# A change to a kernel

A Trainium2 kernel in Tile for eight cores. Each change is traced through the code before it is run; then its result is given, and at the end why.

## The inputs

From the reference program:

~~~python
D_MODEL = 1024
BATCH = 1
SEQ = 256
DEPTH = 2
HG_HEADS = 4
HG_DK = 64
HG_DV = 64
HG_CHUNK = 64
MLA_HEADS = 4
MLA_Q_RANK = 256
MLA_KV_RANK = 128
MLA_NOPE = 64
MLA_ROPE = 32
MLA_V = 64
MLA_QK = MLA_NOPE + MLA_ROPE
ROPE_BASE = 10000.0
CONV_CH = 256
CONV_K = 31
SB_HEADS = 4
SB_HEAD_DIM = 64
N_BRANCH = 4
BRANCH_W = 256
D_FF = 2816
FFN_CONV_K = 3
ATTN_BLOCK = 128
EPS = 1e-6
IN_COLS = (HG_HEADS * HG_DK, HG_HEADS * HG_DK, HG_HEADS * HG_DV, HG_HEADS * HG_DV,
           MLA_Q_RANK, MLA_KV_RANK, MLA_ROPE,
           2 * CONV_CH,
           SB_HEADS * SB_HEAD_DIM, SB_HEADS * SB_HEAD_DIM, SB_HEADS * SB_HEAD_DIM,
           N_BRANCH * D_MODEL)
D_IN = 4 * 256 + 256 + 128 + 32 + 512 + 3 * 256 + 4 * 1024
kernel_name = "hybrid_gated_parallel_mixer_block"
F32 = jnp.float32
_drawn_inputs = setup_float32
def setup_float32(seed: int = 0) -> dict:
    key = jax.random.key(0)
    ks = jax.random.split(key, 24)
    def nrm(k, shape, scale):
        return jax.random.normal(k, shape, F32) * scale
    def gain(k, shape):
        return 1.0 + 0.1 * jax.random.normal(k, shape, F32)
    res_scale = (2.0 * DEPTH) ** -0.5
    L = DEPTH
    return {
        "x": nrm(ks[0], (BATCH, SEQ, D_MODEL), 1.0),
        "g_mix": gain(ks[1], (L, D_MODEL)),
        "w_in": nrm(ks[2], (L, D_MODEL, D_IN), D_MODEL ** -0.5),
        "lb_logits": nrm(ks[3], (L, HG_HEADS * HG_DK), 0.5),
        "g_hg_out": gain(ks[4], (L, HG_DV)),
        "g_q_lat": gain(ks[5], (L, MLA_Q_RANK)),
        "w_uq": nrm(ks[6], (L, MLA_Q_RANK, MLA_HEADS * MLA_QK), MLA_Q_RANK ** -0.5),
        "g_kv_lat": gain(ks[7], (L, MLA_KV_RANK)),
        "w_ukv": nrm(ks[8], (L, MLA_KV_RANK, MLA_HEADS * (MLA_NOPE + MLA_V)), MLA_KV_RANK ** -0.5),
        "g_qk_q": gain(ks[9], (L, MLA_QK)),
        "g_qk_k": gain(ks[10], (L, MLA_QK)),
        "conv_w": nrm(ks[11], (L, CONV_K, CONV_CH), CONV_K ** -0.5),
        "conv_b": nrm(ks[12], (L, CONV_CH), 0.02),
        "conv_ln_g": gain(ks[13], (L, CONV_CH)),
        "conv_ln_b": nrm(ks[14], (L, CONV_CH), 0.02),
        "w_branch": nrm(ks[15], (L, N_BRANCH, BRANCH_W, D_MODEL), BRANCH_W ** -0.5),
        "w_out": nrm(ks[16], (L, D_MODEL, D_MODEL), D_MODEL ** -0.5 * res_scale),
        "g_ffn": gain(ks[17], (L, D_MODEL)),
        "w_up": nrm(ks[18], (L, D_MODEL, 2 * D_FF), D_MODEL ** -0.5),
        "ffn_conv_w": nrm(ks[19], (L, FFN_CONV_K, 2 * D_FF), FFN_CONV_K ** -0.5),
        "ffn_conv_b": nrm(ks[20], (L, 2 * D_FF), 0.02),
        "w_down": nrm(ks[21], (L, D_FF, D_MODEL), D_FF ** -0.5 * res_scale),
    }
def setup_float32(seed=0):
    import zlib
    import numpy as np
    out = dict(_drawn_inputs(seed))
    spreads = {}
    factors = {'lb_logits': 42.143,
     'g_q_lat': 7.816,
     'g_kv_lat': 4.979,
     'g_qk_q': 7.784,
     'g_qk_k': 7.972,
     'conv_b': 5.632,
     'conv_ln_b': 8.0,
     'ffn_conv_b': 5.069}
    for name, (base, spread) in spreads.items():
        noise = np.random.default_rng([zlib.crc32(name.encode()), seed]).standard_normal(out[name].shape)
        drawn = base * np.exp(spread * noise) if base else spread * noise
        out[name] = __import__('jax').numpy.asarray(drawn.astype(out[name].dtype))
    for name, factor in factors.items():
        out[name] = (out[name] * factor).astype(out[name].dtype)
    return out
def setup_inputs():
    return {k: jnp.asarray(v).astype(jnp.bfloat16) for k, v in setup_float32(0).items()}
~~~

## The kernel

This version passes the check below. Parts that the changes do not touch are left out, as marked.

~~~python
import contextlib
import ml_dtypes
import numpy as np
import concourse.bass as bass
import concourse.tile as tile
from concourse import mybir
BF = mybir.dt.bfloat16
F32 = mybir.dt.float32
F16 = mybir.dt.float16
ALU = mybir.AluOpType
ACT = mybir.ActivationFunctionType
AX = mybir.AxisListType
GROUPS = [list(range(8))]
EPS = 1e-6
S = 256
C_HQ, C_HF, C_HV, C_HG, C_CQ, C_CU, C_SQ, C_SK, C_SV, C_GL = 0, 256, 512, 768, 1024, 1440, 1952, 2208, 2464, 2720
FT = (128, 128, 96)
R96 = float(np.sqrt(96.0))
NH = 448 + 448 + 2
def input_shard_spec():
    return {}
def _tables():
# ... lines 23 to 34 left out
    for l in range(1, 8):
        H = 1 << (l - 1)
        low = [x for x in range(128) if (x // H) % 2 == 0]
        a = np.arange(64)
        same = (a[:, None] // H) == (a[None, :] // H)
# ... lines 40 to 46 left out
def kernel(tc, ins, outs):
# ... lines 48 to 52 left out
    SYNC = mybir.DependencyInfo(mybir.DependencyClass.Sync, mybir.DependencyReason.DATA)
    V, T_, Ac, G = nc.vector, nc.tensor, nc.scalar, nc.gpsimd
    MAN = {mybir.EngineType.PE, mybir.EngineType.DVE, mybir.EngineType.Activation, mybir.EngineType.Pool}
    def bc(ap, n, axis=1):
        sh = list(ap.shape)
        return ap.unsqueeze(axis).to_broadcast(sh[:axis] + [n] + sh[axis:])
    flat = lambda ap: ap.rearrange("p a b -> p (a b)")
# ... lines 60 to 65 left out
    ):
        cur = {}
        @contextlib.contextmanager
        def psum(name, a, m, t):
            with tc.psum_pool(name=name, bufs=1) as pool:
                old = dict(cur)
                cur.update(pool=pool, a=a, m=m, t=t)
                yield
                cur.update(old)
        def ps(shape, dt=F32, tag="a"):
            return cur["pool"].tile(shape, dt, tag=tag, bufs=cur[tag], name="ps_" + tag)
        def dep(d, other):
            tc.add_manual_dep(d.ins, other.ins.name, SYNC, reason="load order")
        chain = []
        def ld(out, in_, depth=3, hold=None):
            d = dma(out=out, in_=in_)
            if len(chain) >= depth:
                dep(d, chain[-depth])
            if hold is not None:
                dep(d, hold)
            chain.append(d)
            return d
        sd = nc.scalar.dma_start
        gd = nc.gpsimd.dma_start
        xtm = wk.tile([128, 2, 1024], BF, name="xtm")
        tI = wt.tile([128, 128], F32, name="tI")
        idf = tI[:]
        rowG = wt.tile([8, 128], BF, name="rowG")
        rowA = wt.tile([3, 128], BF, name="rowA")
        rowF = wt.tile([7, 2, 352], BF, name="rowF")
        fbg = wt.tile([1, 2, 352], BF, name="fbg")
        rowC = wt.tile([31, 2, 256], BF, name="rowC")
        rowL = wt.tile([6, 128], BF, name="rowL")
        rowQ = wt.tile([2, 128], BF, name="rowQ")
        rowK = wt.tile([2, 128], BF, name="rowK")
        onesb = wt.tile([128, 256], BF, name="onesb")
# ... lines 102 to 119 left out
        W = [dict(wp=wt.tile([128, 8, 512], BF, name=f"wp{l}")) for l in range(2)]
        def cols(l, c0, off, n, hold=None):
            d = dma(out=W[l]["wp"][:, :, c0:c0 + n], in_=win[l, :, bass.ds(off, n)].rearrange("(k p) c -> p k c", p=128))
            if hold is not None:
                dep(d, hold)
            return d
        def gate_tiles(l):
            w = W[l]
            w["gl"] = wt.tile([128, 8, 4, 128], BF, name=f"wgl{l}", tag="wgl")
            w["br"] = wt.tile([128, 8, 128], BF, name=f"wbr{l}", tag="wbr")
            w["out"] = wt.tile([128, 8, 128], BF, name=f"wout{l}", tag="wout")
        def load_gl(l, hold=None):
            for n in range(4):
                d = dma(out=W[l]["gl"][:, :, n, :], in_=win[l, :, bass.ds(pid * 128 + (C_GL + 1024 * n), 128)].rearrange("(k p) c -> p k c", p=128))
                if hold is not None:
                    dep(d, hold)
        def load_br(l):
            w = W[l]
            ld(w["br"][:], ins["w_branch"][l, :, :, bass.ds(pid * 128, 128)].rearrange("n (k p) c -> p (n k) c", p=128))
            ld(w["out"][:], ins["w_out"][l, :, bass.ds(pid * 128, 128)].rearrange("(k p) c -> p k c", p=128))
        def load_ffn(l):
            w = W[l]
            w["up"] = wt.tile([128, 8, 2, 352], BF, name=f"wup{l}", tag="wup")
            for h in range(2):
                for i in range(2):
                    ld(w["up"][:, 4 * i:4 * i + 4, h, :], ins["w_up"][l, 512 * i:512 * i + 512, bass.ds(pid * 352 + 2816 * h, 352)].rearrange("(k p) c -> p k c", p=128))
            w["dn"] = wt.tile([128, 3, 1024], BF, name=f"wdn{l}", tag="wdn")
            ld(w["dn"][:, 0:2, :], ins["w_down"][l, bass.ds(pid * 352, 256), :].rearrange("(k p) c -> p k c", p=128))
            ld(w["dn"][0:96, 2, :], ins["w_down"][l, bass.ds(pid * 352 + 256, 96), :])
        idb = wt.tile([128, 128], BF, name="idb")
        V.tensor_copy(idb[:], idf)
        onesf = wt.tile([128, 128], F32, name="onesf")
        V.memset(onesf[:], 1.0)
        idh = wt.tile([128, 128], F16, name="idh")
        G.tensor_copy(idh[:], idf)
        id2 = wt.tile([128, 128], F32, name="id2")
        G.tensor_scalar(id2[:], idf, 2.0, None, ALU.mult)
        powc = wt.tile([128, 8], F32, name="powc")
        G.memset(powc[:, 0:6], -0.5)
        G.memset(powc[:, 6:8], 0.5)
        xT = [ex.tile([128, 8, S], BF, name=f"xT{i}") for i in range(2)]
        ub = wt.tile([128, 6, 2 + S], BF, name="ub")
        G.memset(ub[:, :, 0:2], 0.0)
        rb = wt.tile([128, S], F32, name="rb")
        xown = wk.tile([128, 2, 128], BF, name="xown")
        def warm(n):
            pd = ps([128, S], F32, tag="t")
            for _ in range(n):
                T_.matmul(pd[:], onesb[:, 0:128], onesb[:], start=True, stop=True)
        colp = wt.tile([128, 8], F32, name="colp")
        ssx = wk.tile([128, 2], F32, name="ssx")
        junk = wk.tile([128, 1024], BF, name="junk")
        def x_prep():
            warm(10)
            ptc_ = ps([128, 8], BF, tag="t")
            T_.transpose(ptc_[:], rowG[:], idb[0:8, 0:8])
            V.tensor_copy(colp[:], ptc_[:])
            pts = [ps([128, 256], BF, tag=t) for t in "aamm"]
            for k in range(4):
                T_.transpose(pts[k][:, 0:128], xtm[:, 0, 128 * k:128 * k + 128], idb[:])
            for k in range(8):
                if k < 4:
                    pt = pts[k]
                else:
                    pt = ps([128, 256], BF, tag="aamm"[k - 4])
                    T_.transpose(pt[:, 0:128], xtm[:, 0, 128 * k:128 * k + 128], idb[:])
                T_.transpose(pt[:, 128:256], xtm[:, 1, 128 * k:128 * k + 128], idb[:])
                if k % 4 == 1:
                    Ac.activation(xT[0][:, k, :], pt[:], ACT.Copy, scale=colp[:, k:k + 1])
                else:
                    V.tensor_scalar(xT[0][:, k, :], pt[:], colp[:, k:k + 1], None, ALU.mult)
            for j in range(2):
                Ac.activation(junk[:], xtm[:, j, :], ACT.Square, accum_out=ssx[:, j:j + 1])
        def prep_ffn(l):
            w = W[l]
            pt = ps([128, 3, 8], BF, tag="t")
            for m in range(3):
                nc.tensor.transpose(pt[0:FT[m], m, 0:7], rowF[:, l, 128 * m:128 * m + FT[m]], idb[0:7, 0:7])
            fwf = wt.tile([128, 3, 7], F32, name=f"fwf{l}")
            nc.scalar.copy(fwf[:, 0:2, :], pt[:, 0:2, 0:7])
            nc.scalar.copy(fwf[0:96, 2, :], pt[0:96, 2, 0:7])
            w["fwf"] = fwf
        def prep_dg(l, eng):
            w = W[l]
            fwf = w["fwf"]
            dg = wt.tile([128, 3, 6, 128], BF, name=f"dg{l}")
            for m in range(3):
                n = FT[m]
                for i in range(6):
                    eng.tensor_scalar(dg[0:n, m, i, 0:n], idb[0:n, 0:n], fwf[0:n, m, i:i + 1], None, ALU.mult)
            w["dg"] = dg
        def keep_warm(rhs, ident, n):
            pd = ps([128, S], F32, tag="t")
            for _ in range(n):
                nc.tensor.matmul(pd[:], ident, rhs, start=True, stop=True)
        def allgather(dst, src, pattern="R p f -> S p R f", rearr=None):
            with tc.collective(replica_groups=GROUPS, shared_outs=[dst], sems=1) as cc:
                (recv,) = cc.sems
                if rearr:
                    inc = cc.remote_dma_broadcast_einops(dst, src, remote_sem=recv, rearrange=rearr)
                else:
                    inc = cc.remote_dma_broadcast_einops(dst, src, remote_sem=recv, repeat=pattern)
                cc.wait_inc(recv, inc, acquire=[dst])
        def send_x(pn, xold, g, dst, sname):
            gh = wk.tile([128, 1], F32, name="gh", bufs=2)
            nc.gpsimd.tensor_scalar(gh[:], g, 0.5, None, ALU.mult)
            xg = wk.tile([128, S], F32, name="xg", bufs=2)
            nc.gpsimd.tensor_scalar(xg[:], xold[:], g, None, ALU.mult)
            xs = ex.tile([128, S], BF, name="xs_" + sname)
            nc.vector.scalar_tensor_tensor(xs[:], pn[:], gh[:], xg[:], ALU.mult, ALU.add)
            x = wk.tile([128, S], F32, name="x_" + sname)
            nc.vector.scalar_tensor_tensor(x[:], pn[:], 0.5, xold[:], ALU.mult, ALU.add)
            sq = wk.tile([128, S], BF, name="xsq", bufs=2)
# ... lines 233 to 237 left out
            sss = ex.tile([128, 2], F32, name="sss_" + sname)
            nc.vector.tensor_copy(sss[:], pss[:])
            ssa = ex.tile([128, 8, 2], F32, name="ssa_" + sname)
# ... lines 241 to 247 left out
        def stats_a(sst):
            if len(sst.shape) == 3:
                ss = wk.tile([128, 2], F32, name="ss2", bufs=2)
                V.tensor_reduce(ss[:], sst.rearrange("p r f -> p f r"), AX.X, ALU.add)
                sst = ss[:]
            st = wk.tile([128, 2, 2], F32, name="stc", bufs=2)
            V.tensor_scalar(st[:, :, 1], sst, 1.0 / 1024, EPS, ALU.mult, ALU.add)
            i2 = G.tensor_tensor(st[:, :, 0], st[:, :, 1], powc[:, 0:2], ALU.pow)
            dgr = wk.tile([128, 2, 128], F32, name="dgr")
            return st, dgr, i2
        def stats_d(st, dgr):
            for j in range(2):
                V.tensor_scalar(dgr[:, j, :], idf, st[:, j, 0:1], None, ALU.mult)
        def stats_b(dgr):
            prb = ps([128, S], F32, tag="t")
            for j in range(2):
                T_.matmul(prb[:, 128 * j:128 * j + 128], onesf[:], dgr[:, j, :], start=True, stop=True)
            Ac.copy(rb[:], prb[:])
        def bload(name, l2, shape, dt=BF):
            t = wt.tile(shape, dt, name="p_" + name)
            gd(out=t[:], in_=l2)
            return t
        HALF = lambda h: slice(64 * h, 64 * h + 64)
        PER = [dict() for _ in range(4)]
        def cproj(dst, w, c0, X, k_list, first, last):
            for i, k in enumerate(k_list):
                T_.matmul(dst, w[:, k % 8, c0:c0 + 128], X(k), start=(first and i == 0), stop=(last and i == len(k_list) - 1))
        def arm_mla(l, X, sst, ys, gates, hold):
            P_ = PER[0]
# ... lines 277 to 280 left out
            if l == 0:
                P_["ukv"] = wt.tile([128, 2, 256], BF, name="wukv")
                uqx = P_["uq"] = wt.tile([128, 2, 2, 2, 128], BF, name="wuq")
                gkb = wt.tile([128, 2, 32], BF, name="gkb")
                gd(out=gkb[:], in_=ins["g_qk_k"][:, 64:96].partition_broadcast(128))
                P_["csk"] = wt.tile([128, 2, 64], F32, name="t_rope")
                P_["msk"] = wt.tile([128, 128], BF, name="t_mla")
                tq = wt.tile([128, S], F32, name="t_rq")
                dma(out=P_["ukv"][:, 0], in_=ins["w_ukv"][0, :, bass.ds(par * 256, 256)])
                def ld_uq(ll):
                    for m in range(2):
                        dma(out=uqx[:, ll, m, :, 0:96], in_=ins["w_uq"][ll, 128 * m:128 * m + 128, bass.ds(par * 192, 192)].rearrange("p (h c) -> p h c", h=2))
                ld_uq(0)
                dma(out=flat(P_["csk"][:]), in_=tabs[2][:, :])
                dma(out=tq[:], in_=tabs[4][:, :])
                dma(out=P_["msk"][:], in_=tabs[0][:, :])
                load_gl(0)
                dma(out=P_["ukv"][:, 1], in_=ins["w_ukv"][1, :, bass.ds(par * 256, 256)])
                ld_uq(1)
            msk, csk = P_["msk"], P_["csk"][:].rearrange("p j (a f) -> p j a f", a=2)
            v2 = lambda ap: ap.rearrange("p (a b) -> p a b", a=2)
            with tc.manual_schedule(engines=MAN), tc.sbuf_pool(name=f"mla{l}", bufs=1) as wk, psum(f"pmla{l}", 2, 2, 2):
                if l == 0:
                    x_prep()
                st, dgr, _ = stats_a(sst)
                v_ = st[:, :, 1]
                sm = wk.tile([128, 16], F32, name="m_sm")
                V.reciprocal(sm[:, 2:4], v_)
                V.tensor_scalar(sm[:, 12:14], v_, EPS, None, ALU.mult)
                V.tensor_scalar(sm[:, 8:10], v_, 96 * EPS * EPS, None, ALU.mult)
                pkv = ps([128, S], F32, tag="m")
                pkr = ps([128, 2, 32], F32, tag="m")
                pqs_ = [ps([128, S], F32, tag="a") for _ in range(2)]
                last = 15 if l == 0 else 7
                if l == 0:
                    xlo = wk.tile([128, 8, S], BF, name="xlo")
                xf_ = lambda k: X[:, k, :] if k < 8 else xlo[:, k - 8, :]
                def mkv(k):
                    T_.matmul(pkv[:], w[:, k % 8, 256:384], xf_(k), start=(k == 0), stop=(k == last))
                def mkr(k):
                    for j in range(2):
                        T_.matmul(pkr[:, j, :], xf_(k)[:, 128 * j:128 * j + 128], w[:, k % 8, 384:416], start=(k == 0 and j == 0), stop=(k == last and j == 1))
                def mq(m, k):
                    T_.matmul(pqs_[m][:], w[:, k % 8, 128 * m:128 * m + 128], xf_(k), start=(k == 0), stop=(k == last))
                if l == 0:
                    colL = P_["colL"] = wt.tile([128, 6], F32, name="colL")
                    colG = wt.tile([128, 4], F32, name="colG")
# ... lines 328 to 348 left out
                    QT = P_["QT"] = wt.tile([128, 2, S], F32, name="QT")
                    gk = P_["gk"] = wt.tile([128, 2, 2, 2, 32], F32, name="gk")
                    gkr = wt.tile([128, 2, 32], F32, name="gkr")
                    G.tensor_scalar(gkr[:], gkb[:], R96, None, ALU.mult)
                    xs2 = lambda ap: ap.rearrange("p (x f) -> p x f", x=2)
                    for ll in range(2):
# ... lines 355 to 357 left out
                        if ll == 0:
                            sw = lambda l2: [G.tensor_copy(uqx[:, l2, :, :, 96 + 16 * b:112 + 16 * b].rearrange("p m h c -> p (m h) c"), uqx[:, l2, :, :, 80 - 16 * b:96 - 16 * b].rearrange("p m h c -> p (m h) c")) for b in range(2)]
                            sw(0)
                lo = range(8, last + 1) if l == 0 else range(8)
                for k in lo:
# ... lines 363 to 368 left out
                cT = wk.tile([128, 768], BF, name="cT")
                cL = wk.tile([128, 768], BF, name="cL")
                cs = wk.tile([128, 768], BF, name="cs")
                KV = slice(512, 768)
                gkv = colL[:, 4 + l:5 + l]
                kr = wk.tile([128, 2, 32], F32, name="kr")
# ... lines 375 to 378 left out
                krs = wk.tile([128, 2, 32], F32, name="krs")
                G.tensor_tensor(krs[:], kr[:], kr[:], ALU.mult)
                rpk = wk.tile([128, 2, 2, 32], F32, name="rpk")
# ... lines 382 to 384 left out
                kre = wk.tile([128, 2, 32], F32, name="kre")
# ... lines 386 to 401 left out
                M = lambda m: slice(256 * m, 256 * m + 256)
                Ac.activation(cT[:, M(0)], pqs_[0][:], ACT.Copy, scale=gql(0))
                Ac.activation(cs[:, M(0)], pqs_[0][:], ACT.Square)
                dk = wk.tile([128, 6], F32, name="dk")
                rk6 = wk.tile([128, 8], F32, name="rk6")
# ... lines 407 to 410 left out
                kred = wk.tile([128, 2, 2, 32], F32, name="kred")
                zsq = wk.tile([128, 2, 2, 64], F32, name="zsq")
# ... lines 413 to 416 left out
                rk = v2(rk6[:, 0:4])
                V.scalar_tensor_tensor(cL[:, M(0)], pqs_[0][:], gql(0), cT[:, M(0)], ALU.mult, ALU.subtract)
                V.tensor_tensor(kred[:], bc(kre[:], 2, 2), bc(bc(rk6[:, 4:6], 32, 2), 2, 2), ALU.mult)
                Ac.activation(cT[:, M(1)], pqs_[1][:], ACT.Copy, scale=gql(1))
                V.scalar_tensor_tensor(cL[:, M(1)], pqs_[1][:], gql(1), cT[:, M(1)], ALU.mult, ALU.subtract)
                Ac.activation(cs[:, M(1)], pqs_[1][:], ACT.Square)
                if l == 0:
                    for ll in range(2):
                        Ac.activation(QT[0:64, ll, :], tq[0:64, :], ACT.Copy, scale=colG[0:64, 2 + ll:3 + ll])
                        Ac.activation(QT[64:128, ll, :], tq[64:128, :], ACT.Copy, scale=colG[64:128, ll:ll + 1])
                kf = wk.tile([128, 2, 2, 128], F32, name="kf")
                V.tensor_tensor(kf[:, :, :, 0:64], pz4[:, :, :, 0:64], bc(rk, 64, 3), ALU.mult)
                V.tensor_tensor(kf[:, :, :, 64:128], bc(kred[:].rearrange("p j d f -> p j (d f)"), 2, 2), bc(rk, 64, 3), ALU.mult)
                pqz = ps([128, 2, S], F32, tag="m")
# ... lines 431 to 437 left out
                qT = wk.tile([128, 2, S], F32, name="qT")
                qsq = wk.tile([96, 2, S], BF, name="qsq")
                Ac.activation(qsq[:], pqz[0:96], ACT.Square)
                kT = wk.tile([128, 2, S], F32, name="kT")
                ptk = ps([128, 2, 2, 128], F32, tag="a")
# ... lines 443 to 450 left out
                for j in range(2):
                    for h in range(2):
                        T_.matmul(pst[:, 4 + 2 * j + h:5 + 2 * j + h], qsq[:, h, 128 * j:128 * j + 128], onesb[0:96, 0:1], start=True, stop=True)
                V.scalar_tensor_tensor(sm[:, 10:12], pst[:, 2:4], 96 * EPS / 256, sm[:, 8:10], ALU.mult, ALU.add)
                qd = wk.tile([128, 2, 2], F32, name="qd")
                rq = wk.tile([128, 4], F32, name="rq")
                V.tensor_tensor(qd[:], v2(pst[:, 4:8]), bc(sm[:, 10:12], 2, 2), ALU.add)
                G.tensor_tensor(rq[:], flat(qd[:]), powc[:, 0:4], ALU.pow)
                e1 = wk.tile([128, 2], F32, name="e1")
                V.reciprocal(e1[:], rk6[:, 4:6])
                V.tensor_tensor(e1[:], e1[:], st[:, :, 0], ALU.mult)
                vm = wk.tile([128, 2, 2, 64], F16, name="vm")
                for j in range(2):
                    Ac.activation(vm[:, j], pz4[:, j, :, 64:128], ACT.Copy, scale=e1[:, j:j + 1])
                mx = wk.tile([128, 3, 2, 2], F32, name="mx")
                pe = wk.tile([128, 2, 384], F16, name="pe")
                pT = wk.tile([128, 2, 384], F16, name="pT")
                pscs = []
                for h in range(2):
                    psc = ps([128, 384], F32, tag="m" if h else "a")
                    T_.matmul(psc[:, 0:128], idb[:], msk[:], start=True, stop=False)
                    T_.matmul(psc[:, 256:384], idb[:], msk[:], start=False, stop=False)
                    T_.matmul(psc[:, 0:128], qT[:, h, 0:128], kT[:, h, 0:128], start=False, stop=False)
                    T_.matmul(psc[:, 128:256], qT[:, h, 128:256], kT[:, h, 0:128], start=False, stop=False)
                    T_.matmul(psc[:, 256:384], qT[:, h, 128:256], kT[:, h, 128:256], start=False, stop=True)
                    pscs.append(psc)
                SEG = (slice(0, 128), slice(128, 384))
# ... lines 478 to 484 left out
                for h in range(2):
# ... lines 486 to 488 left out
                    ptp[h] = ps([128, 384], F16, tag="t")
                    T_.transpose(ptp[h][:, 0:128], pe[:, h, 0:128], idh[:])
                    T_.transpose(ptp[h][:, 128:256], pe[:, h, 128:256], idh[:])
                    T_.transpose(ptp[h][:, 256:384], pe[:, h, 256:384], idh[:])
                    (V.tensor_copy if h else Ac.copy)(pT[:, h, :], ptp[h][:])
                pom = ps([128, S], F32, tag="a")
                for h in range(2):
                    T_.matmul(pom[HALF(h), :], vm[:, 0, h, :], pT[:, h, 0:256], start=True, stop=False)
                    T_.matmul(pom[HALF(h), 128:256], vm[:, 1, h, :], pT[:, h, 256:384], start=False, stop=True)
                Ac.copy(ys[:], pom[:])
                stats_d(st, dgr)
                stats_b(dgr)
                gates(1)
                if l == 0:
                    sw(1)
        def arm_hgrn(l, X, sst, ys, gates, hold):
            P_ = PER[1]
            w = W[l]["wp"]
            for c_, o_ in enumerate((C_HF, C_HQ, C_HV, C_HG)):
                cols(l, 128 * c_, par * 128 + o_, 128, hold if c_ == 0 else None)
            if l == 0:
                P_["tab"] = wt.tile([128, NH], BF, name="t_hg")
                dma(out=P_["tab"][:], in_=tabs[3][:, :])
                P_["gho"] = wt.tile([128, 2, 64], BF, name="gho")
                sd(out=P_["gho"][:], in_=ins["g_hg_out"][:, :].partition_broadcast(128))
                lbr = P_["lbr"] = wt.tile([2, 128], BF, name="lbr")
                sd(out=lbr[:], in_=ins["lb_logits"][:, bass.ds(par * 128, 128)])
                load_gl(0)
            msk = P_["tab"][:, 0:448].rearrange("p (a b) -> p a b", a=7)
# ... lines 518 to 520 left out
            with tc.manual_schedule(engines=MAN), tc.sbuf_pool(name=f"hgrn{l}", bufs=1) as wk, psum(f"phgrn{l}", 2, 2, 2):
# ... lines 522 to 534 left out
                rh = wk.tile([128, 2], F32, name="rh")
                V.tensor_scalar(rh[:], st[:, :, 0], 0.5, None, ALU.mult)
                th = wk.tile([128, S], F32, name="th")
                V.tensor_tensor(th[:], pf, rb[:], ALU.mult)
                Ac.activation(th[:], th[:], ACT.Tanh, scale=0.5)
                hh = wk.tile([128, S], F32, name="hh")
                V.scalar_tensor_tensor(hh[:], pqh, 0.5, rb[:], ALU.mult, ALU.mult)
                tq = wk.tile([128, S], F32, name="tq")
                Ac.activation(tq[:], hh[:], ACT.Tanh)
                lb = P_.get("lb")
                PB = wk.tile([128, 2, S], F32, name="PB")
                QK = wk.tile([128, 2, S], F32, name="QK")
# ... lines 547 to 554 left out
                vv = wk.tile([128, 2, 128], BF, name="h_vv")
                tg = wk.tile([128, 2, 128], F32, name="tg")
# ... lines 557 to 559 left out
                tot = wk.tile([128, 7, 128], F32, name="tot")
                KQ = wk.tile([128, 8, 2, 128], BF, name="KQ")
                def lu(ap, H):
                    v = ap.rearrange("p (b t h) -> p b t h", t=2, h=H)
                    return v[:, :, 0, :], v[:, :, 1, :]
                def at(ap, off, dims):
                    return bass.AP(tensor=ap.tensor, offset=ap.offset + off, ap=[ap.ap[0]] + dims)
# ... lines 567 to 575 left out
                for lv in range(1, 9):
                    H = 1 << (lv - 1)
# ... lines 578 to 583 left out
                    if lv == 1:
                        vp = wk.tile([128, 2, 7, 64], BF, name="vp")
# ... lines 586 to 591 left out
                        pAs = [ps([128, 7, 64], F32, tag=t_) for t_ in "am"]
# ... lines 593 to 600 left out
                    if lv == 3:
                        sg = wk.tile([128, 2, 128], F32, name="sg")
                        V.scalar_tensor_tensor(sg[:], tg[:], 1.0, ptv[:, :, 128:256], ALU.add, ALU.mult)
                    if lv == 3:
                        qk = wk.tile([128, S], BF, name="qk")
# ... lines 606 to 610 left out
                    if lv == 5:
# ... lines 612 to 614 left out
                        dg4 = wk.tile([128, 2, 2], F32, name="dg4")
                        Ac.copy(dg4[:], pdg[:])
                        dgA = wk.tile([128, 2, 2, 128], BF, name="dgA")
                        for j in range(2):
                            for h in range(2):
                                Ac.activation(dgA[:, j, h, :], idb[:], ACT.Copy, scale=dg4[:, j, h:h + 1])
                am = wk.tile([128, 2, 7, 64], BF, name="am")
                for j in range(2):
                    V.tensor_tensor(am[:, j], pAs[j][:], msk, ALU.mult)
                a8 = wk.tile([128, 2, 128], BF, name="a8")
                for h in range(2):
                    Ac.copy(a8[:, h, :], pA8[h][:])
                sg2 = wk.tile([128, 4, 64], F32, name="sg2")
                rgho = wk.tile([128, 2, 64], F32, name="rgho")
# ... lines 629 to 631 left out
                oT = ps([128, S], F32, tag="a")
# ... lines 633 to 635 left out
                for j in range(2):
                    for lv in range(1, 8):
                        H = 1 << (lv - 1)
# ... lines 639 to 643 left out
                osq = wk.tile([128, S], BF, name="osq")
                Ac.activation(osq[:], oT[:], ACT.Square)
                oS = wk.tile([128, S], F32, name="oS")
# ... lines 647 to 650 left out
                ot = wk.tile([128, 2, 4], F32, name="ot")
                V.tensor_scalar(ot[:, 0, :], flat(poss[:]), 1.0 / 64, EPS, ALU.mult, ALU.add)
                G.tensor_tensor(ot[:, 1, :], ot[:, 0, :], powc[:, 0:4], ALU.pow)
                gs = wk.tile([128, 4, 64], BF, name="gs")
                V.tensor_tensor(gs[:], sg2[:], bc(ot[:, 1, :], 64, 2), ALU.mult)
                pgT = ps([128, S], BF, tag="t")
                for j in range(2):
                    T_.transpose(pgT[:, 128 * j:128 * j + 128], gs[:, 2 * j:2 * j + 2, :].rearrange("p h v -> p (h v)"), idb[:])
                V.tensor_tensor(ys[:], oS[:], pgT[:], ALU.mult)
                if l == 0:
                    gates(1)
                if l == 0:
                    ptl = ps([128, 2], BF, tag="t")
                    T_.transpose(ptl[:], P_["lbr"][:], idb[0:2, 0:2])
                    lb = wt.tile([128, 6], F32, name="lb")
                    V.tensor_copy(lb[:, 0:2], ptl[:])
                    V.tensor_tensor(lb[:, 2:3], lb[:, 1:2], lb[:, 0:1], ALU.subtract)
                    Ac.activation(lb[:, 3:4], lb[:, 2:3], ACT.Tanh, scale=0.5)
                    V.tensor_scalar(lb[:, 4:5], lb[:, 3:4], 0.25, 0.75, ALU.mult, ALU.add)
                    V.tensor_scalar(lb[:, 5:6], lb[:, 3:4], -0.25, 0.25, ALU.mult, ALU.add)
                    P_["lb"] = lb
        def arm_sb(l, X, sst, ys, gates, hold):
            P_ = PER[2]
            w = W[l]["wp"]
            for c_, o_ in enumerate((C_SK, C_SQ, C_SV)):
                cols(l, 128 * c_, par * 128 + o_, 128, hold if c_ == 0 else None)
            if l == 0:
                P_["tab"] = wt.tile([128, 384], BF, name="t_sb")
                dma(out=P_["tab"][:], in_=tabs[1][:, :])
                load_gl(0)
                P_["zer"] = wt.tile([128, S], BF, name="zer")
                G.memset(P_["zer"][:], 0.0)
            tab, zer = P_["tab"], P_["zer"]
            SEG = (slice(0, 128), slice(128, 384))
            with tc.manual_schedule(engines=MAN), tc.sbuf_pool(name=f"sb{l}", bufs=1) as wk, psum(f"psb{l}", 2, 2, 2):
# ... lines 686 to 693 left out
                skT = wk.tile([128, S], BF, name="skT")
                V.tensor_tensor(skT[:], pkq[:, 0, :], rb[:], ALU.mult)
                sqT = wk.tile([128, S], BF, name="sqT")
                Ac.copy(sqT[:], pkq[:, 1, :])
                r16 = wk.tile([128, 2], F32, name="r16")
                V.tensor_scalar(r16[:], st[:, :, 0], 0.0625, None, ALU.mult)
                tz = wk.tile([128, 2, 384], F32, name="tz")
                bm = wk.tile([128, 2, 384], F32, name="bm")
                um = wk.tile([128, 2, 384], F32, name="um")
                Pw = wk.tile([128, 2, 386], F32, name="Pw")
                ww = wk.tile([128, 2, 384], BF, name="ww")
                wT = wk.tile([128, 2, 384], BF, name="wT")
                vv = wk.tile([128, 2, 128], BF, name="s_vv")
# ... lines 707 to 740 left out
        def arm_conv(l, X, sst, ys, gates, hold):
            P_ = PER[3]
# ... lines 743 to 747 left out
            if l == 0:
                P_["cb"] = wt.tile([1, 2, 256], BF, name="cb")
                sd(out=P_["cb"][:], in_=ins["conv_b"][:, :].unsqueeze(0))
                lnb = wt.tile([128, 2, 2, 256], BF, name="lnb")
# ... lines 752 to 754 left out
                P_["u"] = wt.tile([128, 2, 192], BF, name="u")
                G.memset(P_["u"][:], 0.0)
                P_["cw0"] = wt.tile([128, 2, 31], F32, name="cw0")
            u = P_["u"]
            with tc.manual_schedule(engines=MAN), tc.sbuf_pool(name=f"conv{l}", bufs=1) as wk, psum(f"pconv{l}", 2, 2, 2):
# ... lines 760 to 782 left out
                rbw = wk.tile([128, 160], F32, name="rbw")
                V.tensor_scalar(rbw[:], rb[:, bass.ds(par * 96, 160)], 0.5, None, ALU.mult)
                cg = wk.tile([128, 2, 160], F32, name="cg")
                ca = wk.tile([128, 2, 160], F32, name="ca")
# ... lines 787 to 802 left out
                if l == 0:
                    cln = wt.tile([128, 2, 2, 256], F32, name="cln")
# ... lines 805 to 808 left out
                cv = wk.tile([128, 2, 128], F32, name="cv")
# ... lines 810 to 815 left out
                bs = wk.tile([128, 6], F32, name="bs")
                V.bn_stats(bs[:], pcf)
                mv = wk.tile([128, 4], F32, name="mv")
# ... lines 819 to 821 left out
                xn = wk.tile([128, 256], F32, name="xn")
                V.scalar_tensor_tensor(xn[:], pcf, mv[:, 0:1], cln[:, 0, l, :], ALU.subtract, ALU.mult)
                V.scalar_tensor_tensor(xn[:], xn[:], mv[:, 3:4], cln[:, 1, l, :], ALU.mult, ALU.add)
                tn = wk.tile([128, 256], F32, name="tn")
                Ac.activation(tn[:], xn[:], ACT.Tanh)
                yc = wk.tile([128, 256], BF, name="yc")
# ... lines 828 to 838 left out
        cdg = [wt.tile([128, 2, 31, 128], BF, name=f"cdg{i}") for i in range(2)]
        cw1 = wt.tile([128, 2, 31], F32, name="cw1")
        def build_taps(ll, cw, lo, hi, eng):
            for e in range(lo, hi):
                m, tap = e // 31, e % 31
                sc, o_ = cw[:, m, tap:tap + 1], cdg[ll][:, m, tap, :]
                if eng is Ac:
                    Ac.activation(o_, idb[:], ACT.Copy, scale=sc)
                else:
                    eng.tensor_scalar(o_, idb[:], sc, None, ALU.mult)
        sst = ssx[:]
        xr = None
        hold = None
        for l in range(2):
            w = W[l]
            X = xT[0]
            ys = ex.tile([128, S], F16, name="ys", bufs=1)
            pool_g, pool_b = contextlib.ExitStack(), contextlib.ExitStack()
            pool_g.enter_context(psum(f"pg{l}", 2, 0, 0))
            pgs = [ps([128, 2, S], F32) for _ in range(2)]
            def gate_mm(n2):
                for n in range(2):
                    for k in range(8):
                        T_.matmul(pgs[n2][:, n, :], w["gl"][:, k, 2 * n2 + n, :], X[:, k, :], start=(k == 0), stop=(k == 7))
            args = (l, X, sst, ys, gate_mm, hold)
            gate_tiles(l)
            if l == 1:
                load_gl(1, hold)
                load_br(1)
            with tc.If(kind < 2) as c0:
                with tc.If(kind == 0) as c1:
                    arm_mla(*args)
                with c1.Else():
                    arm_hgrn(*args)
            with c0.Else():
                with tc.If(kind == 3) as c2:
                    arm_conv(*args)
                with c2.Else():
                    arm_sb(*args)
            if l == 0:
                load_br(0)
                ld(xown[:], ins["x"][0, :, bass.ds(pid * 128, 128)].rearrange("(j p) d -> p j d", p=128))
            load_ffn(l)
            pool_b.enter_context(psum(f"pb{l}", 2, 2, 2))
            man = contextlib.ExitStack()
            man.enter_context(tc.manual_schedule(engines={mybir.EngineType.PE, mybir.EngineType.DVE, mybir.EngineType.Activation}))
            warm(10)
            ye = ex.tile([128, 8, S], F16, name="ye", bufs=1)
            allgather(ye[:], ys[:])
            tgl = wk.tile([128, 4, S], F32, name="tgl")
            def gate_out(n2):
                tg_ = tgl[:, 2 * n2:2 * n2 + 2, :]
                V.tensor_tensor(tg_, pgs[n2][:], bc(rb[:], 2), ALU.mult)
                Ac.activation(tg_, tg_, ACT.Tanh, scale=0.5)
            gate_out(0)
            gate_out(1)
            pm_ = ps([128, S], F32, tag="t")
            mg = wk.tile([128, 4, S], F16, name="mg")
            for n2 in range(2):
                pb = ps([128, 2, S], F32, tag="m")
                for n in range(2):
                    br = 2 * n2 + n
                    for kt in range(2):
                        rhs = ye[:, 6:8, 128 * kt:128 * kt + 128] if br == 2 else ye[:, (2, 0, None, 4)[br] + kt, :]
                        T_.matmul(pb[:, n, :], w["br"][:, 2 * br + kt, :], rhs, start=(kt == 0), stop=(kt == 1))
                    V.scalar_tensor_tensor(mg[:, br, :], tgl[:, br, :], 1.0, pb[:, n, :], ALU.add, ALU.mult)
                    T_.matmul(pm_[:], idh[:], mg[:, br, :], start=(br == 0), stop=(br == 3))
            ms = ex.tile([128, S], F16, name="ms", bufs=1)
            Ac.copy(ms[:], pm_[:])
            keep_warm(ms[:], idh[:], 10)
            if l == 0:
                xr = wk.tile([128, S], F32, name="xr")
                pt = ps([128, 256], BF, tag="t")
                for j in range(2):
                    T_.transpose(pt[:, 128 * j:128 * j + 128], xown[:, j, :], idb[:])
                Ac.copy(xr[:], pt[:])
                colc = wt.tile([128, 3], F32, name="colc")
                ptc_ = ps([128, 3], BF, tag="t")
                T_.transpose(ptc_[:], rowA[:], idb[0:3, 0:3])
                V.tensor_copy(colc[:], ptc_[:])
                prep_ffn(0)
# ... lines 920 to 925 left out
            me = ex.tile([128, 8, S], F16, name="me", bufs=1)
# ... lines 927 to 942 left out
            hid = wk.tile([128, 3, S], BF, name="hid")
            fwf = w["fwf"]
            ai = ex.tile([128, 8, S], BF, name="ai", bufs=1)
# ... lines 946 to 956 left out
            def conv(m):
# ... lines 958 to 964 left out
                tf = wk.tile([128, S], F32, name="tf", bufs=2)
                nc.scalar.activation(tf[0:n], pcv[0:n, 1, :], ACT.Tanh, scale=0.5)
                sf = wk.tile([128, S], F32, name="sf", bufs=2)
# ... lines 968 to 972 left out
            def down(m):
                n = FT[m]
                for d in range(8):
                    nc.tensor.matmul(pds[d // 2][:, d % 2, :], w["dn"][0:n, m, 128 * d:128 * d + 128], hid[0:n, m, :], start=(m == 0 and d % 2 == 0), stop=(m == 2 and d % 2 == 1))
# ... lines 977 to 983 left out
            ao = ex.tile([128, 8, S], BF, name="ao", tag="ye", bufs=1)
# ... lines 985 to 993 left out
            else:
                xt = ex.tile([128, 2, 128], BF, name="xt")
# ... lines 996 to 1001 left out
                xe = ex.tile([128, 2, 1024], BF, name="xe", tag="me", bufs=1)
# ... lines 1003 to 1007 left out
~~~

## The check

Each version is built for the chip and then run in the instruction-level simulator with its race detector on. The run must end, and the outputs must be finite and agree with the reference within bounds. A version can fail by a data race, a semaphore race, a deadlock, NaN or inf, wrong values, a read of memory that it has not written, or a refusal by the build. The simulator fills memory that was never written with NaN and refuses most reads of bytes that still belong to an earlier tile. Tile gives a tile its slot at its first write; tiles of one tag take their slots in the order in which the code first writes them, while other ready work may be reordered; a deadlock over slots is found when the kernel is built.

## Change 1, to the kernel above

~~~diff
--- before.py
+++ after.py
@@ -133,9 +133,9 @@
                 d = dma(out=W[l]["gl"][:, :, n, :], in_=win[l, :, bass.ds(pid * 128 + (C_GL + 1024 * n), 128)].rearrange("(k p) c -> p k c", p=128))
                 if hold is not None:
                     dep(d, hold)
-        def load_br(l):
+        def load_br(l, hold=None):
             w = W[l]
-            ld(w["br"][:], ins["w_branch"][l, :, :, bass.ds(pid * 128, 128)].rearrange("n (k p) c -> p (n k) c", p=128))
+            ld(w["br"][:], ins["w_branch"][l, :, :, bass.ds(pid * 128, 128)].rearrange("n (k p) c -> p (n k) c", p=128), hold=hold)
             ld(w["out"][:], ins["w_out"][l, :, bass.ds(pid * 128, 128)].rearrange("(k p) c -> p k c", p=128))
         def load_ffn(l):
             w = W[l]
@@ -169,27 +169,28 @@
         colp = wt.tile([128, 8], F32, name="colp")
         ssx = wk.tile([128, 2], F32, name="ssx")
         junk = wk.tile([128, 1024], BF, name="junk")
+        tdum = wk.tile([128, 1], F32, name="tdum")
+        Ac.activation(tdum[:], onesf[:, 0:1], ACT.Tanh)
+        xps = []
+        def x_first(pgs):
+            xps.extend(flat(t[:]).bitcast(BF).rearrange("p (k t) -> p k t", k=4) for t in pgs)
+            for k in range(8):
+                T_.transpose(xps[k // 4][:, k % 4, 0:128], xtm[:, 0, 128 * k:128 * k + 128], idb[:])
+            for j in range(2):
+                Ac.activation(junk[:], xtm[:, j, :], ACT.Square, accum_out=ssx[:, j:j + 1])
         def x_prep():
-            warm(10)
+            for k in range(8):
+                pt = xps[k // 4][:, k % 4, :]
+                T_.transpose(pt[:, 128:256], xtm[:, 1, 128 * k:128 * k + 128], idb[:])
+                if k == 6:
+                    Ac.activation(xT[0][:, k, :], pt[:], ACT.Copy, scale=colp[:, k:k + 1])
+                else:
+                    V.tensor_scalar(xT[0][:, k, :], pt[:], colp[:, k:k + 1], None, ALU.mult)
+        with psum("p0", 2, 2, 2):
+            warm(5)
             ptc_ = ps([128, 8], BF, tag="t")
             T_.transpose(ptc_[:], rowG[:], idb[0:8, 0:8])
             V.tensor_copy(colp[:], ptc_[:])
-            pts = [ps([128, 256], BF, tag=t) for t in "aamm"]
-            for k in range(4):
-                T_.transpose(pts[k][:, 0:128], xtm[:, 0, 128 * k:128 * k + 128], idb[:])
-            for k in range(8):
-                if k < 4:
-                    pt = pts[k]
-                else:
-                    pt = ps([128, 256], BF, tag="aamm"[k - 4])
-                    T_.transpose(pt[:, 0:128], xtm[:, 0, 128 * k:128 * k + 128], idb[:])
-                T_.transpose(pt[:, 128:256], xtm[:, 1, 128 * k:128 * k + 128], idb[:])
-                if k % 4 == 1:
-                    Ac.activation(xT[0][:, k, :], pt[:], ACT.Copy, scale=colp[:, k:k + 1])
-                else:
-                    V.tensor_scalar(xT[0][:, k, :], pt[:], colp[:, k:k + 1], None, ALU.mult)
-            for j in range(2):
-                Ac.activation(junk[:], xtm[:, j, :], ACT.Square, accum_out=ssx[:, j:j + 1])
         def prep_ffn(l):
             w = W[l]
             pt = ps([128, 3, 8], BF, tag="t")
@@ -302,12 +303,8 @@
             with tc.manual_schedule(engines=MAN), tc.sbuf_pool(name=f"mla{l}", bufs=1) as wk, psum(f"pmla{l}", 2, 2, 2):
                 if l == 0:
                     x_prep()
-                st, dgr, _ = stats_a(sst)
-                v_ = st[:, :, 1]
-                sm = wk.tile([128, 16], F32, name="m_sm")
-                V.reciprocal(sm[:, 2:4], v_)
-                V.tensor_scalar(sm[:, 12:14], v_, EPS, None, ALU.mult)
-                V.tensor_scalar(sm[:, 8:10], v_, 96 * EPS * EPS, None, ALU.mult)
+                if l == 1:
+                    st, dgr, _ = stats_a(sst)
                 pkv = ps([128, S], F32, tag="m")
                 pkr = ps([128, 2, 32], F32, tag="m")
                 pqs_ = [ps([128, S], F32, tag="a") for _ in range(2)]
@@ -358,6 +355,13 @@
                         if ll == 0:
                             sw = lambda l2: [G.tensor_copy(uqx[:, l2, :, :, 96 + 16 * b:112 + 16 * b].rearrange("p m h c -> p (m h) c"), uqx[:, l2, :, :, 80 - 16 * b:96 - 16 * b].rearrange("p m h c -> p (m h) c")) for b in range(2)]
                             sw(0)
+                if l == 0:
+                    st, dgr, _ = stats_a(sst)
+                v_ = st[:, :, 1]
+                sm = wk.tile([128, 16], F32, name="m_sm")
+                V.reciprocal(sm[:, 2:4], v_)
+                V.tensor_scalar(sm[:, 12:14], v_, EPS, None, ALU.mult)
+                V.tensor_scalar(sm[:, 8:10], v_, 96 * EPS * EPS, None, ALU.mult)
                 lo = range(8, last + 1) if l == 0 else range(8)
                 for k in lo:
                     mkv(k)
@@ -427,6 +431,7 @@
                 kf = wk.tile([128, 2, 2, 128], F32, name="kf")
                 V.tensor_tensor(kf[:, :, :, 0:64], pz4[:, :, :, 0:64], bc(rk, 64, 3), ALU.mult)
                 V.tensor_tensor(kf[:, :, :, 64:128], bc(kred[:].rearrange("p j d f -> p j (d f)"), 2, 2), bc(rk, 64, 3), ALU.mult)
+                stats_d(st, dgr)
                 pqz = ps([128, 2, S], F32, tag="m")
                 for h in range(2):
                     for m in range(2):
@@ -462,6 +467,9 @@
                 vm = wk.tile([128, 2, 2, 64], F16, name="vm")
                 for j in range(2):
                     Ac.activation(vm[:, j], pz4[:, j, :, 64:128], ACT.Copy, scale=e1[:, j:j + 1])
+                if l == 0:
+                    sw(1)
+                stats_b(dgr)
                 mx = wk.tile([128, 3, 2, 2], F32, name="mx")
                 pe = wk.tile([128, 2, 384], F16, name="pe")
                 pT = wk.tile([128, 2, 384], F16, name="pT")
@@ -496,11 +504,7 @@
                     T_.matmul(pom[HALF(h), :], vm[:, 0, h, :], pT[:, h, 0:256], start=True, stop=False)
                     T_.matmul(pom[HALF(h), 128:256], vm[:, 1, h, :], pT[:, h, 256:384], start=False, stop=True)
                 Ac.copy(ys[:], pom[:])
-                stats_d(st, dgr)
-                stats_b(dgr)
                 gates(1)
-                if l == 0:
-                    sw(1)
         def arm_hgrn(l, X, sst, ys, gates, hold):
             P_ = PER[1]
             w = W[l]["wp"]
@@ -629,36 +633,6 @@
                 for j in range(2):
                     G.tensor_scalar(rgho[:, j, :], P_["gho"][:, l, :], rh[:, j:j + 1], None, ALU.mult)
                 G.tensor_tensor(sg2[:].rearrange("p (j h) v -> p j h v", j=2), sg[:].rearrange("p j (h v) -> p j h v", h=2), bc(rgho[:], 2, 2), ALU.mult)
-                oT = ps([128, S], F32, tag="a")
-                for h in range(2):
-                    for j in range(2):
-                        T_.matmul(oT[HALF(h), 128 * j:128 * j + 128], vv[:, j, HALF(h)], dgA[:, j, h, :], start=(j == 0), stop=False)
-                for j in range(2):
-                    for lv in range(1, 8):
-                        H = 1 << (lv - 1)
-                        for h in range(2):
-                            o_ = lu(oT[HALF(h), 128 * j:128 * j + 128], H)[1]
-                            T_.matmul(o_, vp[HALF(h), j, lv - 1, :], am[HALF(h), j, lv - 1, :], start=False, stop=False)
-                for h in range(2):
-                    T_.matmul(oT[HALF(h), 128:256], vv[:, 0, HALF(h)], a8[:, h, :], start=False, stop=True)
-                osq = wk.tile([128, S], BF, name="osq")
-                Ac.activation(osq[:], oT[:], ACT.Square)
-                oS = wk.tile([128, S], F32, name="oS")
-                V.tensor_copy(oS[:], oT[:])
-                poss = ps([128, 2, 2], F32, tag="t")
-                for j in range(2):
-                    T_.matmul(poss[:, j, :], osq[:, 128 * j:128 * j + 128], hmask, start=True, stop=True)
-                ot = wk.tile([128, 2, 4], F32, name="ot")
-                V.tensor_scalar(ot[:, 0, :], flat(poss[:]), 1.0 / 64, EPS, ALU.mult, ALU.add)
-                G.tensor_tensor(ot[:, 1, :], ot[:, 0, :], powc[:, 0:4], ALU.pow)
-                gs = wk.tile([128, 4, 64], BF, name="gs")
-                V.tensor_tensor(gs[:], sg2[:], bc(ot[:, 1, :], 64, 2), ALU.mult)
-                pgT = ps([128, S], BF, tag="t")
-                for j in range(2):
-                    T_.transpose(pgT[:, 128 * j:128 * j + 128], gs[:, 2 * j:2 * j + 2, :].rearrange("p h v -> p (h v)"), idb[:])
-                V.tensor_tensor(ys[:], oS[:], pgT[:], ALU.mult)
-                if l == 0:
-                    gates(1)
                 if l == 0:
                     ptl = ps([128, 2], BF, tag="t")
                     T_.transpose(ptl[:], P_["lbr"][:], idb[0:2, 0:2])
@@ -669,6 +643,36 @@
                     V.tensor_scalar(lb[:, 4:5], lb[:, 3:4], 0.25, 0.75, ALU.mult, ALU.add)
                     V.tensor_scalar(lb[:, 5:6], lb[:, 3:4], -0.25, 0.25, ALU.mult, ALU.add)
                     P_["lb"] = lb
+                oT = ps([128, S], F32, tag="a")
+                for h in range(2):
+                    for j in range(2):
+                        T_.matmul(oT[HALF(h), 128 * j:128 * j + 128], vv[:, j, HALF(h)], dgA[:, j, h, :], start=(j == 0), stop=False)
+                for j in range(2):
+                    for lv in range(1, 8):
+                        H = 1 << (lv - 1)
+                        for h in range(2):
+                            o_ = lu(oT[HALF(h), 128 * j:128 * j + 128], H)[1]
+                            T_.matmul(o_, vp[HALF(h), j, lv - 1, :], am[HALF(h), j, lv - 1, :], start=False, stop=False)
+                for h in range(2):
+                    T_.matmul(oT[HALF(h), 128:256], vv[:, 0, HALF(h)], a8[:, h, :], start=False, stop=True)
+                osq = wk.tile([128, S], BF, name="osq")
+                Ac.activation(osq[:], oT[:], ACT.Square)
+                oS = wk.tile([128, S], F32, name="oS")
+                V.tensor_copy(oS[:], oT[:])
+                poss = ps([128, 2, 2], F32, tag="t")
+                for j in range(2):
+                    T_.matmul(poss[:, j, :], osq[:, 128 * j:128 * j + 128], hmask, start=True, stop=True)
+                ot = wk.tile([128, 2, 4], F32, name="ot")
+                V.tensor_scalar(ot[:, 0, :], flat(poss[:]), 1.0 / 64, EPS, ALU.mult, ALU.add)
+                G.tensor_tensor(ot[:, 1, :], ot[:, 0, :], powc[:, 0:4], ALU.pow)
+                gs = wk.tile([128, 4, 64], BF, name="gs")
+                V.tensor_tensor(gs[:], sg2[:], bc(ot[:, 1, :], 64, 2), ALU.mult)
+                pgT = ps([128, S], BF, tag="t")
+                for j in range(2):
+                    T_.transpose(pgT[:, 128 * j:128 * j + 128], gs[:, 2 * j:2 * j + 2, :].rearrange("p h v -> p (h v)"), idb[:])
+                V.tensor_tensor(ys[:], oS[:], pgT[:], ALU.mult)
+                if l == 0:
+                    gates(1)
         def arm_sb(l, X, sst, ys, gates, hold):
             P_ = PER[2]
             w = W[l]["wp"]
@@ -856,6 +860,9 @@
             pool_g, pool_b = contextlib.ExitStack(), contextlib.ExitStack()
             pool_g.enter_context(psum(f"pg{l}", 2, 0, 0))
             pgs = [ps([128, 2, S], F32) for _ in range(2)]
+            if l == 0:
+                with tc.manual_schedule(engines=MAN):
+                    x_first(pgs)
             def gate_mm(n2):
                 for n in range(2):
                     for k in range(8):
@@ -864,7 +871,7 @@
             gate_tiles(l)
             if l == 1:
                 load_gl(1, hold)
-                load_br(1)
+                here = Ac.copy(ssc[:], flat(sst))
             with tc.If(kind < 2) as c0:
                 with tc.If(kind == 0) as c1:
                     arm_mla(*args)
@@ -877,7 +884,10 @@
                     arm_sb(*args)
             if l == 0:
                 load_br(0)
+                ssc = wk.tile([128, 16], F32, name="ssc")
                 ld(xown[:], ins["x"][0, :, bass.ds(pid * 128, 128)].rearrange("(j p) d -> p j d", p=128))
+            else:
+                load_br(1, here)
             load_ffn(l)
             pool_b.enter_context(psum(f"pb{l}", 2, 2, 2))
             man = contextlib.ExitStack()
@@ -894,15 +904,14 @@
             gate_out(1)
             pm_ = ps([128, S], F32, tag="t")
             mg = wk.tile([128, 4, S], F16, name="mg")
-            for n2 in range(2):
-                pb = ps([128, 2, S], F32, tag="m")
-                for n in range(2):
-                    br = 2 * n2 + n
-                    for kt in range(2):
-                        rhs = ye[:, 6:8, 128 * kt:128 * kt + 128] if br == 2 else ye[:, (2, 0, None, 4)[br] + kt, :]
-                        T_.matmul(pb[:, n, :], w["br"][:, 2 * br + kt, :], rhs, start=(kt == 0), stop=(kt == 1))
-                    V.scalar_tensor_tensor(mg[:, br, :], tgl[:, br, :], 1.0, pb[:, n, :], ALU.add, ALU.mult)
-                    T_.matmul(pm_[:], idh[:], mg[:, br, :], start=(br == 0), stop=(br == 3))
+            pbs = [ps([128, 2, S], F32, tag="m") for _ in range(2)]
+            for br in range(4):
+                for kt in range(2):
+                    rhs = ye[:, 6:8, 128 * kt:128 * kt + 128] if br == 2 else ye[:, (2, 0, None, 4)[br] + kt, :]
+                    T_.matmul(pbs[br // 2][:, br % 2, :], w["br"][:, 2 * br + kt, :], rhs, start=(kt == 0), stop=(kt == 1))
+            for br in range(4):
+                V.scalar_tensor_tensor(mg[:, br, :], tgl[:, br, :], 1.0, pbs[br // 2][:, br % 2, :], ALU.add, ALU.mult)
+                T_.matmul(pm_[:], idh[:], mg[:, br, :], start=(br == 0), stop=(br == 3))
             ms = ex.tile([128, S], F16, name="ms", bufs=1)
             Ac.copy(ms[:], pm_[:])
             keep_warm(ms[:], idh[:], 10)
~~~

### Trace

1. The hunks, in order.
- `load_br` gains `hold`, passed to the `ld` of `w["br"]`.
- Setup: new `tdum`. `x_first(pgs)` transposes rows 0-127 of x into bf16 views of the gate banks and writes `ssx`. `x_prep` does the second halves and fills `xT[0]`. Pool `p0` holds the warm-up and the `colp` transpose.
- `arm_mla`: for l == 0 `stats_a` moves down, and the `sm` lines move for both layers. `stats_d` moves after `kf`; `sw(1)` and `stats_b` move after `vm`.
- `arm_hgrn`: the `lb` block moves ahead of `oT`.
- Loop: `x_first` under `manual_schedule`; new `ssc` and `here`; `load_br(1, here)` after the arms.
- Merge: both `pb` tiles are taken first, with eight matmuls, then four V ops and four `pm_` matmuls.

2. Setup names. `tdum` is written from `onesf[:, 0:1]`, which `V.memset(onesf[:], 1.0)` fills earlier. Its size is 4 bytes per partition, and `ssc` is 64 bytes, so no space sum is needed. `colp` is now written before the arms from `rowG` and read in `x_prep`; both accesses go through tiles that Tile tracks. The lines loading `rowG` and filling `onesb` are not printed, but the old `x_prep` read the same two tiles.

3. PSUM space. `p0` takes 2+2+2 = 6 banks and closes at the end of its `with`. `pg0` then takes 2, and an arm's pool 6, giving 8 of 8. The only tiles written in `p0` are `pd` and `ptc_`, tag "t". `ptc_` is read by `V.tensor_copy(colp[:], ptc_[:])`; `pd` has no reader. After closing, `cur.update(old)` leaves the old keys if `old` was empty, but the next `psum` overwrites all of them.

4. The view. `pgs[i]` is [128, 2, 256] F32, 2048 bytes, one bank. `flat` gives 512 F32, the bitcast 1024 BF, and `k=4` leaves t = 256. For k = 0 the slice is bytes 0-255 of bank 0; for k = 3 it starts at byte 1536; for k = 4 it is bank 1, byte 0; for k = 7 bank 1, byte 1536. In `x_prep` the second half of k = 7 ends at byte 2048. Input and output of the transpose are both BF. Every run is 128 elements from a 4-byte boundary, so the pairwise 2-byte transpose writes that the Trainium skill's PSUM page describes fall on their own addresses.

5. Do the later transposes destroy the first halves? The same page states that a transpose clears the bank's bits and overwrites only its own elements; bytes not written keep their data. Nothing accumulates here, so eight transposes in a bank are harmless, and each `pt` has both halves written before its V or Ac read.

6. Is there a bank conflict between the PE write for k = 1 and V's read for k = 0, both in bank 0? Both go through the same tile, and Tile serializes same-bank accesses of two engines within a tensor. The Ac read at k = 6 shares bank 1 with V's k = 5 and k = 7 and is covered by the same mechanism.

7. Gate matmuls on those banks: `gate_mm(n2)` writes `pgs[n2]` with `start=(k == 0)`. Its rhs is `X[:, k, :]`, the tile `xT[0]` that `x_prep` fills, and the overwrite of the `pgs` tile follows its V/Ac readers as a tracked WAR. The n = 1 start clears bits after n = 0 has had all eight matmuls, so no open sum is lost. The call sites of `x_prep` in the other three arms are left out.

8. `ssx` moves from the arms to before `tc.If`. `sst = ssx[:]` stands ahead of the loop, and `stats_a` reads it inside the arm. Only xtm and `junk` are otherwise touched.

9. `arm_mla`, l == 0. Is `st` used between its old place and its new place? The printed lines there name `pkv`, `pkr`, `pqs_`, `colL`, `QT`, `gk` and `uqx`, not `st` or `sm`; two stretches (328-348 and 355-357) are unseen. `v_` and `sm` follow the assignment in both layers. G's pow now sits behind `sw(0)`, which waits on the `ld_uq(0)` DMA issued before the manual block; that DMA needs nothing from G's later work, so no cycle.

10. `stats_d(st, dgr)` follows `stats_a` on V and writes `dgr`. `stats_b` takes a "t" slot for `prb`; can that wait for something later? With two slots, an earlier "t" tile must be released if both are taken. Printed reads of `pst` end at `qd`, and `pz4` at `vm`, both ahead of `stats_b`. `ptp` is allocated later and waits for `Ac.copy(rb[:], prb[:])`, an Act instruction ahead of the exponentials. PE, V and Act all follow program order, so no circular wait arises from printed lines. `rb` is read at `gate_out`, still after this write.

11. `sw(1)` moves up in the code. It reads `uqx[:, 1]`, loaded by `ld_uq(1)`, and layer 1 is its consumer. It makes G wait for that DMA.

12. `arm_hgrn`. `ptl` takes "t" before `poss` and `pgT`. `pA8` was read by the `a8` copies above it, and `pdg` by `dg4`. `lb` was fetched above by `P_.get("lb")`; the rebinding comes after any use of the fetched value and is stored for layer 1. `lbr` arrives by `sd` before the block. The `oT` matmuls that read `am` start after `pAs[0]` is consumed by `am`.

13. `here = Ac.copy(ssc[:], flat(sst))` runs only at l == 1; `ssc` is bound in iteration 0 after its arms. `stats_a`'s rearrange "p r f" and `ssa` [128, 8, 2] give 16 columns, matching [128, 16]. The assignment of `sst` is among left-out lines. `load_br(1, here)` adds one edge from an Act copy that precedes the arms to a DMA after them: forward, no cycle. `w["br"]` for layer 1 is written before its matmuls, and the reuse of tag "wbr" is a WAR Tile tracks.

14. Merge: `pbs` uses both "m" slots of `pb`. Bank 0 holds br 0 (columns 0-255) and br 1 (256-511). br 1's start clears bits, but br 0 has had its stop matmul already, so its data stays for V. Each bank's reads wait for the writes. `pm_` accumulates br 0 to 3 in its own "t" bank with one start. `ye` indices are unchanged: 2, 0, 6:8, 4.

15. Weighing: the riskiest new access is the use of the gate banks as bf16 staging across the `If`; it is closed by `X` being the rhs of every gate matmul and by tracked accesses of the same tile. The remaining doubt is in unseen lines: a use of `st` in the l == 0 setup, or a late reader of a "t" tile. No fault follows from the printed code, so a pass is forecast.

Verdict before the run: it passes the check (chance of passing: 83 in 100).

### Result

The version passed the check.

## Why change 1 passed

A near version deadlocked:

~~~text
concourse.bass_interp.DeadlockException: Deadlock detected!
Tile ps_a_231 (needed by I-455, InstMatmult from kernel.py::869) is waiting for a slot of tag 'a' of pool 'pg0' (bufs=2); all of that tag's slots are held by ps_a_218, ps_a_219.
If the tiles on a line above must be live at the same time, raise bufs= for their tag or give some of them another tag.
Core 0, ins I-456, InstMatmult from kernel.py::869 deadlocked waiting for instruction I-455, InstMatmult from kernel.py::869 to start in instruction I-456
Core 0, ins I-457, InstMatmult from kernel.py::869 deadlocked waiting for instruction I-456, InstMatmult from kernel.py::869 to start in instruction I-457
[cut]
~~~

From that version to this one:

~~~diff
--- before.py
+++ after.py
@@ -173,6 +173,6 @@
         Ac.activation(tdum[:], onesf[:, 0:1], ACT.Tanh)
         xps = []
-        def x_first():
-            xps.extend(ps([128, 4, 256], BF) for _ in range(2))
+        def x_first(pgs):
+            xps.extend(flat(t[:]).bitcast(BF).rearrange("p (k t) -> p k t", k=4) for t in pgs)
             for k in range(8):
                 T_.transpose(xps[k // 4][:, k % 4, 0:128], xtm[:, 0, 128 * k:128 * k + 128], idb[:])
@@ -860,8 +860,8 @@
             pool_g, pool_b = contextlib.ExitStack(), contextlib.ExitStack()
             pool_g.enter_context(psum(f"pg{l}", 2, 0, 0))
+            pgs = [ps([128, 2, S], F32) for _ in range(2)]
             if l == 0:
                 with tc.manual_schedule(engines=MAN):
-                    x_first()
-            pgs = [ps([128, 2, S], F32) for _ in range(2)]
+                    x_first(pgs)
             def gate_mm(n2):
                 for n in range(2):
~~~

The easiest place to break is the reuse of the two gate banks: bf16 staging for x, then the gate sums. Pool `pg0` has two slots of tag "a". The passing version makes its two tiles once, in `pgs = [ps([128, 2, S], F32) for _ in range(2)]`, ahead of `x_first(pgs)`, and `flat(t[:]).bitcast(BF)` only makes views. The gate matmul therefore needs no new slot; it waits on the readers in `x_prep` as an ordinary dependency on the same tile.

The near version took two tiles in `x_first()` and two more for `pgs`, four on two slots. The message says `ps_a_231`, needed by a matmul of `gate_mm`, waits for tag 'a' of `pg0`, whose slots `ps_a_218` and `ps_a_219` hold; those are likely the two `xps` tiles. Tile's rule is that a tile's release depends on all its accessors. The `xps` readers sit in `x_prep`, called inside the arms of `tc.If`, and `gate_mm` is passed into the same arms. Likely the release cannot come before the gate matmul asks; the `x_prep` calls of the other arms are left out. The deciding rule is the slot count in the code and message, together with that release rule. The near version gives no program, so nothing reaches a chip.

The trace in hindsight. The forecast was right. Steps 4 to 7, taken up in 15, decided it: views of the same tile, all accesses tracked. They argue bytes and order, never that a second pair of tiles would need slots of `pg0`; that risk stayed unnamed. Step 3, "`p0` takes 2+2+2 = 6 banks", is false: only tag "t" is given tiles there, so 2 banks. Steps 9, 10 and 12 rest on left-out lines: uses of `st`, the tags of `pst` and `pz4`, and the uses of `lb`. The pass settles the doubts of step 15 for the simulator: no early use of `st` and no late reader of a "t" tile broke the run.

To carry over. When a change stages data in a PSUM pool whose slots later tiles of the same tag need, and the staging is read inside conditional arms that also write those tiles, count tiles against `bufs` and check whether the code views one tile or allocates a second.
